# A change to a kernel

A Trainium2 kernel in raw Bass. Each change is traced through the code before it is run; then its result is given, and at the end why.

## The inputs

From the reference program:

~~~python
D_MODEL = 1024
BATCH = 1
SEQ = 256
DEPTH = 2
N_A_LAYERS = DEPTH // 2
N_B_LAYERS = DEPTH - N_A_LAYERS
N_DENSE = (DEPTH + 1) // 2
N_MOE = DEPTH // 2
DN_HEADS = 8
DN_DK = 128
DN_DV = 128
DN_CONV = 4
DN_CHUNK = 64
SW_Q_HEADS = 16
SW_KV_HEADS = 4
SW_HEAD_DIM = 64
SW_WINDOW = 128
SW_BLOCK = 128
D_FF = 2816
N_EXPERTS = 8
TOP_K = 2
D_EXPERT = 2816
DEEP_ALPHA = (2 * DEPTH) ** 0.25
DEEP_BETA = (8 * DEPTH) ** -0.25
LN_EPS = 1e-5
RMS_EPS = 1e-6
kernel_name = "yoco_deltanet_swa_sink_alibi_moe_deepnorm"
_drawn_inputs = setup_inputs
def setup_inputs(seed: int = 0) -> dict:
    key = jax.random.key(seed)
    ks = jax.random.split(key, 20)
    f32 = jnp.float32
    D = D_MODEL
    def nrm(k, shape, scale):
        return jax.random.normal(k, shape, f32) * scale
    dn_in_width = 2 * DN_HEADS * DN_DK + 2 * DN_HEADS * DN_DV + 2 * DN_HEADS
    dt = jnp.exp(jax.random.uniform(ks[3], (N_A_LAYERS, DN_HEADS), f32,
                                    math_log(1e-3), math_log(1e-1)))
    dt_bias = dt + jnp.log(-jnp.expm1(-dt))
    n_kv = SW_KV_HEADS * SW_HEAD_DIM
    w_k = nrm(ks[7], (D, n_kv), D ** -0.5)
    w_v = nrm(ks[8], (D, n_kv), D ** -0.5 * DEEP_BETA)
    return {
        "x": jax.random.normal(ks[0], (BATCH, SEQ, D), f32),
        "dn_w_in": nrm(ks[1], (N_A_LAYERS, D, dn_in_width), D ** -0.5),
        "dn_conv_w": nrm(ks[2], (N_A_LAYERS, DN_CONV, 2 * DN_HEADS * DN_DK + DN_HEADS * DN_DV), DN_CONV ** -0.5),
        "dn_a_log": jnp.log(jax.random.uniform(ks[4], (N_A_LAYERS, DN_HEADS), f32, 1.0, 16.0)),
        "dn_dt_bias": dt_bias,
        "dn_norm_w": 1.0 + nrm(ks[5], (N_A_LAYERS, DN_DV), 0.02),
        "dn_w_out": nrm(ks[6], (N_A_LAYERS, DN_HEADS * DN_DV, D), (DN_HEADS * DN_DV) ** -0.5 * DEEP_BETA),
        "w_kv_shared": jnp.concatenate([w_k, w_v], axis=1),
        "sw_w_q": nrm(ks[9], (N_B_LAYERS, D, SW_Q_HEADS * SW_HEAD_DIM), D ** -0.5),
        "sw_sinks": nrm(ks[10], (N_B_LAYERS, SW_Q_HEADS), 1.0),
        "sw_w_out": nrm(ks[11], (N_B_LAYERS, SW_Q_HEADS * SW_HEAD_DIM, D), (SW_Q_HEADS * SW_HEAD_DIM) ** -0.5 * DEEP_BETA),
        "ffn_w_gu": nrm(ks[12], (N_DENSE, D, 2 * D_FF), D ** -0.5),
        "ffn_w_down": nrm(ks[13], (N_DENSE, D_FF, D), D_FF ** -0.5 * DEEP_BETA),
        "moe_w_router": nrm(ks[14], (N_MOE, D, N_EXPERTS), D ** -0.5),
        "moe_w_gu": nrm(ks[15], (N_MOE, N_EXPERTS, D, 2 * D_EXPERT), D ** -0.5),
        "moe_w_down": nrm(ks[16], (N_MOE, N_EXPERTS, D_EXPERT, D), D_EXPERT ** -0.5 * DEEP_BETA),
        "ln_g": 1.0 + nrm(ks[17], (DEPTH, 2, D), 0.02),
        "ln_b": nrm(ks[18], (DEPTH, 2, D), 0.02),
    }
def setup_inputs(seed=0):
    import zlib
    import numpy as np
    out = dict(_drawn_inputs(seed))
    spreads = {}
    factors = {'dn_norm_w': 8.0, 'sw_sinks': 4.658}
    for name, (base, spread) in spreads.items():
        noise = np.random.default_rng([zlib.crc32(name.encode()), seed]).standard_normal(out[name].shape)
        drawn = base * np.exp(spread * noise) if base else spread * noise
        out[name] = __import__('jax').numpy.asarray(drawn.astype(out[name].dtype))
    for name, factor in factors.items():
        out[name] = (out[name] * factor).astype(out[name].dtype)
    return out
~~~

## The kernel

This version passes the check below. Parts that the changes do not touch are left out, as marked.

~~~python
from contextlib import ExitStack
import concourse.bass as bass
from concourse import mybir
ALU = mybir.AluOpType
ACT = mybir.ActivationFunctionType
AX = mybir.AxisListType
F32 = mybir.dt.float32
F32R = mybir.dt.float32r
U32 = mybir.dt.uint32
I32 = mybir.dt.int32
P = 128
BIG = 1.0e30
# ... lines 13 to 16 left out
def trunk(nc, x_in, w_in, conv_w, a_log, dt_bias, norm_w, w_out, w_kv, w_q, sinks, w_o, w_gu, w_down,
          w_router, moe_gu, moe_down, ln_g, ln_b, out):
    _, T, D = x_in.shape
    NB = T // P
    KD = D // P
# ... lines 22 to 26 left out
    HKV = 4
# ... lines 28 to 52 left out
    with ctx:
# ... lines 54 to 73 left out
        ps = ctx.enter_context(nc.psum_tensor("ps", [P, 8, 512], F32))
# ... lines 75 to 120 left out
        with ExitStack() as a:
            kT2 = sb("kT2", [P, HKV, 2, T], where=a)
            vB = sb("vB", [P, NB, HKV * HD], where=a)
            qT = sb("qT", [P, KD, T], where=a)
# ... lines 125 to 157 left out
        row = sb("row", [P, 6, NB, 1], I32)
# ... lines 159 to 161 left out
        before = sb("before", [P, E, E])
# ... lines 163 to 197 left out
        o_mm, o_sq, o_ms, o_rms, o_done = (sem(f"o_{n}") for n in ("mm", "sq", "ms", "rms", "done"))
# ... lines 199 to 201 left out
        kB_act, kB_dve, vB_here, qB_here = sem("kB_act"), sem("kB_dve"), sem("vB_here"), sem("qB_here")
# ... lines 203 to 242 left out
        def _(sp_):
            def load(j, it, src, view, **dims):
# ... lines 245 to 247 left out
                for half in range(2):
                    if len(dst.shape) == 4:
                        d, s = dst[:, :, half, :], src[:, :, half, :]
                    else:
                        k = slice(half * dst.shape[1] // 2, (half + 1) * dst.shape[1] // 2)
# ... lines 253 to 309 left out
        def _(pool):
# ... lines 311 to 355 left out
            for gr in range(4):
                s = slice(4 * gr, 4 * gr + 4)
# ... lines 358 to 360 left out
            for gr in range(4):
                s = slice(4 * gr, 4 * gr + 4)
# ... lines 363 to 371 left out
            for gr in range(4):
                s = slice(4 * gr, 4 * gr + 4)
# ... lines 374 to 412 left out
            link(pool.memset(kT2[64:128, :, 0, :], 0.0))
            link(pool.memset(kT2[0:64, :, 1, :], 0.0))
# ... lines 415 to 467 left out
        def _(act):
# ... lines 469 to 540 left out
            for gr in range(4):
                s = slice(4 * gr, 4 * gr + 4)
# ... lines 543 to 575 left out
            for q in range(4, 4 * 7):
                s = slice(4 * (q % 4), 4 * (q % 4) + 4)
# ... lines 578 to 639 left out
            for m in range(2):
                copy(kT2[0:64, 2 * m, 0, :], ps[0:64, m, 0:T]).then_inc(kB_act, 1)
                copy(kT2[64:128, 2 * m, 1, :], ps[0:64, m, 0:T]).then_inc(kB_act, 1)
            cut_hi(U_KV + 1 + AHEAD)
            def queries(u):
                used(U_Q + u)
                for m in range(2):
                    copy(qT[:, 2 * u + m, :], ps[:, Q_BANK[u % 2], m * T:(m + 1) * T],
# ... lines 648 to 780 left out
        def _(dve):
# ... lines 782 to 848 left out
            half = slice(0, UNIT // 2), slice(UNIT // 2, UNIT)
# ... lines 850 to 904 left out
            for gr in range(4):
                s = slice(4 * gr, 4 * gr + 4)
# ... lines 907 to 912 left out
            for gr in range(4):
                s = slice(4 * gr, 4 * gr + 4)
# ... lines 915 to 926 left out
            for i in range(8):
                gr, hs = i % 4, slice(4 * (i % 2), 4 * (i % 2) + 4)
# ... lines 929 to 939 left out
            def decayed(gr):
                s = slice(4 * gr, 4 * gr + 4)
# ... lines 942 to 945 left out
            def join(q):
                s = slice(4 * (q % 4), 4 * (q % 4) + 4)
# ... lines 948 to 977 left out
            def mean_square(gr):
                b, hs = gr // 2, slice(4 * (gr % 2), 4 * (gr % 2) + 4)
                dve.wait_ge(o_sq, gr + 1)
                s = slice(4 * gr, 4 * gr + 4)
                dve.scalar_tensor_tensor(out=ms[:, s], in0=ms[:, s], scalar=1.0 / DK, in1=ss[:, 0, hs, b],
                                         op0=ALU.mult, op1=ALU.add).then_inc(o_ms, 1)
            def gated(gr):
                dve.wait_ge(o_rms, gr + 1)
                for i in range(4):
                    n_ = 4 * gr + i
                    h = 4 * (gr % 2) + i
                    last = dve.scalar_tensor_tensor(out=Tm[:, n_, :], in0=ps[:, O_BANK[gr], i * P:(i + 1) * P],
                                                    scalar=fo[:, n_:n_ + 1], in1=zn[:, gr // 2, h * P:(h + 1) * P],
                                                    op0=ALU.mult, op1=ALU.mult)
                last.then_inc(o_done, 1)
            dve.wait_ge(zn_done, 2)
            mean_square(0)
            mean_square(1)
            gated(0)
            gated(1)
            mean_square(2)
            turn(1, (0, 1))
            gated(2)
            mean_square(3)
            gated(3)
            turn(1, (2, 3))
            for u in range(2):
                cut_lo(U_OUT + u + AHEAD)
            norm(0, 0, U_OUT + 3)
            turn(2)
            for u in range(2, 4):
                cut_lo(U_OUT + u + AHEAD)
            def ffn_rest(c):
                dve.wait_ge(ffn_hi, c + 1)
                s = slice(2 * c, 2 * c + 2)
                dve.tensor_tensor(hT_lo[:, s, :], hf[:, c % 2, :].rearrange("p (m t) -> p m t", m=2),
                                  hT_hi[:, s, :].bitcast(F32), ALU.subtract).then_inc(ffn_lo, 1)
            def add_part(c, t):
                dve.wait_ge(ffn_part, 2 * c + t + 1)
                if t == 0 and c >= 1:
                    dve.wait_ge(ffn_silu, c)
                if t == 1 and c >= 1:
                    dve.wait_ge(ffn_act, c)
                bank = 4 * (c % 2) + 2 * t
                dve.tensor_tensor(whole[:, t, :].rearrange("p (m t) -> p m t", m=2), ps[:, bank:bank + 2, 0:T],
                                  part[:, t, :].rearrange("p (m t) -> p m t", m=2), ALU.add).then_inc(ffn_sum, 1)
            for c in range(FC):
                cut_lo(U_GU + 2 * c + AHEAD)
                add_part(c, 0)
                if c >= 1:
                    ffn_rest(c - 1)
                cut_lo(U_GU + 2 * c + 1 + AHEAD)
                add_part(c, 1)
                dve.wait_ge(ffn_sum, 2 * c + 2)
                dve.wait_ge(ffn_silu, c + 1)
                if c >= 2:
                    dve.wait_ge(ffn_lo, c - 1)
                dve.tensor_tensor(hf[:, c % 2, :], whole[:, 1, :], sg[:, c % 2, :], ALU.mult).then_inc(ffn_act, 1)
            ffn_rest(FC - 1)
            for u in range(FC - 2):
                cut_lo(U_DOWN + u + AHEAD)
            norm(1, 4, U_DOWN + FC - 1)
            turn(3)
            for u in range(FC - 2, FC):
                cut_lo(U_DOWN + u + AHEAD)
            cut_lo(U_KV + AHEAD)
            used(U_KV)
            for m in range(2):
                dve.tensor_copy(kT2[0:64, 2 * m + 1, 0, :], ps[64:128, m, 0:T]).then_inc(kB_dve, 1)
                dve.tensor_copy(kT2[64:128, 2 * m + 1, 1, :], ps[64:128, m, 0:T]).then_inc(kB_dve, 1)
            cut_lo(U_KV + 1 + AHEAD)
            used(U_KV + 1)
            dve.tensor_copy(vB[:, :, :], ps[:, 6:8, 0:HKV * HD]).then_inc(vB_here, 1)
            dve.wait_ge(sink_here, 16)
            dve.wait_ge(consts, 4)
            def scores(gi):
                st = gi % 2
                dve.wait_ge(sc_mm, gi + 1)
                if gi >= 3:
                    dve.wait_ge(pt_mm, 3 * (gi - 2))
                for i in range(GQ):
                    slope = 2.0 ** (-8.0 * (GQ * gi + i + 1) / HQ)
# ... lines 1060 to 1066 stand in the diff
                link(dve.tensor_reduce(smax[:, st, 0, :], sS[:, gi % 3, :, 0:P], AX.X, ALU.max))
                step(dve.tensor_reduce(smax[:, st, 1, :], sS[:, gi % 3, :, P:3 * P], AX.X, ALU.max))
                skb = sk[:, GQ * gi:GQ * gi + GQ].unsqueeze(1).to_broadcast([P, NB, GQ])
                step(dve.tensor_tensor(smax[:, st, :, :], smax[:, st, :, :], skb, ALU.max))
                link(dve.tensor_scalar(nmax[:, st, :, :], smax[:, st, :, :], -1.0, None, ALU.mult))
                dve.tensor_tensor(ske[:, st, :, :], skb, smax[:, st, :, :], ALU.subtract).then_inc(sc_max, 1)
            def probs(gi):
                st = gi % 2
                dve.wait_ge(sc_exp, gi + 1)
                step(dve.tensor_tensor(ssum[:, st, :, :], ssum[:, st, :, :], ske[:, st, :, :], ALU.add))
                step(dve.reciprocal(sinv[:, st, :, :], ssum[:, st, :, :]))
                dve.tensor_tensor(sS[:, gi % 3, :, 0:P], sS[:, gi % 3, :, 0:P], over(sinv[:, st, 0, :]), ALU.mult)
                dve.tensor_tensor(sS[:, gi % 3, :, P:3 * P], sS[:, gi % 3, :, P:3 * P], over(sinv[:, st, 1, :], 2 * P),
                                  ALU.mult).then_inc(sc_prob, 1)
            def attended(gi):
                dve.wait_ge(pv_hi, gi + 1)
                s = slice(2 * gi, 2 * gi + 2)
                dve.tensor_tensor(oT_lo[:, s, :], ps[:, 6, :].rearrange("p (k t) -> p k t", k=2),
                                  oT_hi[:, s, :].bitcast(F32), ALU.subtract).then_inc(pv_lo, 1)
            cut_lo(U_Q + 0 + AHEAD)
            scores(0)
            cut_lo(U_Q + 1 + AHEAD)
            scores(1)
            probs(0)
            cut_lo(U_Q + 2 + AHEAD)
            scores(2)
            probs(1)
            attended(0)
            scores(3)
            probs(2)
            attended(1)
            probs(3)
            attended(2)
            cut_lo(U_Q + 3 + AHEAD)
            cut_lo(U_O + 0 + AHEAD)
            attended(3)
            cut_lo(U_O + 1 + AHEAD)
            norm(2, 0, U_O + 3)
            dve.wait_ge(turned, 20)
            dve.tensor_copy(xT_part(xTf, 3), ps[:, 7, :].rearrange("p (k t) -> p k t", k=4)).then_inc(xT_dve, 1)
            each = [P, NB, E]
            square = [P, NB * E, E]
            other = lgs[:, :, :].unsqueeze(2).to_broadcast([P, NB, E, E])
            own = lgs[:, :, :].unsqueeze(3).to_broadcast([P, NB, E, E])
            def by_block(t):
                return t.rearrange("p (b e) f -> p b e f", b=NB)
            dve.wait_ge(consts, 3)
            dve.wait_ge(lg_mm, 2)
            step(dve.tensor_copy(lgs[:, :, :], ps[:, 4, 0:NB * E].rearrange("p (b e) -> p b e", b=NB)))
            link(dve.tensor_tensor(by_block(tied[:, :, :]), other, own, ALU.is_equal))
            link(dve.tensor_tensor(by_block(beaten[:, :, 0:E]), other, own, ALU.is_gt))
            settle()
            step(dve.tensor_tensor(by_block(beaten[:, :, E:2 * E]), by_block(tied[:, :, :]),
                                   before[:, :, :].unsqueeze(1).to_broadcast([P, NB, E, E]), ALU.mult))
            step(dve.tensor_reduce(rank[:, :, :], by_block(beaten[:, :, :]), AX.X, ALU.add))
            dve.tensor_scalar(sel[:, :, :], rank[:, :, :], 2.0, None, ALU.is_lt).then_inc(sel_here, 1)
            dve.wait_ge(sel_here, 1)
            dve.wait_ge(pos_mm, 1)
            step(dve.tensor_tensor(place[:, :, :], ps[:, 5, 0:NB * E].rearrange("p (b e) -> p b e", b=NB), sel[:, :, :], ALU.mult))
            for b in range(NB):
                last = dve.tensor_scalar(oneh[:, b, :], iota[:, :], place[:, b, 0:1], None, ALU.is_equal)
            last.then_inc(oneh_here, 1)
            cut_lo(U_O + 2 + AHEAD)
            def route():
                for i in range(2):
                    link(dve.tensor_scalar(pick[:, i, :, :], rank[:, :, :], float(i), None, ALU.is_equal))
                where = rowno[:, 0, :].rearrange("p (b e) -> p b e", b=NB)
                link(dve.tensor_tensor(where, place[:, :, :], first_row[:, :].unsqueeze(1).to_broadcast(each), ALU.add))
                link(dve.tensor_tensor(stored[:, 0, :, :], place[:, :, :], last_place[:, :].unsqueeze(1).to_broadcast(each), ALU.is_le))
                link(dve.tensor_scalar(stored[:, 1, :, :], place[:, :, :], float(P), None, ALU.is_gt))
                settle()
                step(dve.tensor_tensor(rowno[:, 1:3, :], stored[:, :, :, :].rearrange("p q b e -> p q (b e)"),
                                       rowno[:, 0:1, :].to_broadcast([P, 2, NB * E]), ALU.mult))
                link(dve.tensor_tensor(prow[:, :, :, :].rearrange("p (q i) b e -> p q i (b e)", i=2),
                                       pick[:, :, :, :].rearrange("p i b e -> p i (b e)").unsqueeze(1).to_broadcast([P, 3, 2, NB * E]),
                                       rowno[:, :, :].unsqueeze(2).to_broadcast([P, 3, 2, NB * E]), ALU.mult))
                for i in range(2):
                    link(dve.tensor_tensor(top[:, i, :, :], pick[:, i, :, :], lgs[:, :, :], ALU.mult))
                dve.wait_ge(pos_mm, 2)
                link(dve.tensor_reduce(cmax[:, :], ps[:, 4, 2 * E:3 * E], AX.X, ALU.max))
# ... lines 1147 to 1238 left out
            def add_spread(n_, b, i):
                dve.wait_ge(spread, n_)
                c = slice(512 * i, 512 * i + 512)
# ... lines 1242 to 1262 left out
        def _(pe):
            def mm(dst, lhsT, rhs, start, stop):
                return pe.matmul(dst, lhsT, rhs, start=start, stop=stop)
# ... lines 1266 to 1286 left out
            def to_channels(j, banks, turned_now=None, halves_of=range(2)):
# ... lines 1288 to 1291 left out
                for m in halves_of:
                    dst = banks[m]
                    c = slice(m * P, m * P + P)
# ... lines 1295 to 1306 left out
            def to_tokens(units, k0, nk, first, final, dsts, a_hi, a_lo, norm_follows=False, need=None):
                width = dsts[0][0].shape[1]
                for b in range(NB):
                    t = slice(b * P, b * P + P)
# ... lines 1311 to 1406 left out
            for gr in range(4):
# ... lines 1408 to 1413 left out
                t = slice(P * (gr // 2), P * (gr // 2) + P)
# ... lines 1415 to 1431 left out
            def second(q):
# ... lines 1433 to 1435 left out
                for i in range(4):
                    n_ = 4 * (q % 4) + i
                    c = slice(i * P, (i + 1) * P)
# ... lines 1439 to 1452 left out
            pe.wait_ge(kscaled, 2)
            def group(bank, products, s):
                for i in range(4):
                    for n_, (lhsT, rhs) in enumerate(products(i)):
                        last = mm(ps[:, bank, i * P:(i + 1) * P], lhsT, rhs, n_ == 0, n_ == len(products(i)) - 1)
                last.then_inc(s, 1)
            for hh in range(2):
                group(hh, lambda i: [(Nm[:, 4 * hh + i, :], vb[:, 0, 4 * hh + i, :])], scan_mm)
            for hh in range(2):
                group(2 + hh, lambda i: [(kt[:, 1, 4 * hh + i, :], Nm[:, H + 4 * hh + i, :])], scan_mm)
            for hh in range(2):
                pe.wait_ge(scan_ev, hh + 1)
                group(4 + hh, lambda i: [(kt[:, 0, 4 * hh + i, :], vb[:, 0, 4 * hh + i, :])], scan_mm)
            for hh in range(2):
                group(6 + hh, lambda i: [(DT[:, 4 * hh + i, :], vb[:, 0, 4 * hh + i, :])], o_mm)
            for hh in range(2):
                pe.wait_ge(scan_ev, 4 + hh + 1)
                group(hh, lambda i: [(Nm[:, H + 4 * hh + i, :], vb[:, 1, 4 * hh + i, :]),
                                     (W_[:, 4 * hh + i, :], S_[:, 4 * hh + i, :])], scan_mm)
            def turn_out(groups):
                turn(1, lambda b, k: Tm[:, b * H + k, :], lambda s: pe.wait_ge(o_done, s + 1), groups)
            for hh in range(2):
                pe.wait_ge(scan_ev, 6 + hh + 1)
                pe.wait_ge(qg_here, 1)
                group(2 + hh, lambda i: [(conv[:, 4 * hh + i, P:T], S_[:, 4 * hh + i, :]),
                                         (DT[:, H + 4 * hh + i, :], vb[:, 1, 4 * hh + i, :])], o_mm)
                if hh == 0:
                    turn_out((0, 1))
            def project_out_block(u, b):
                ready(U_OUT + u)
                w_hi = slot(hi, U_OUT + u).rearrange("p (k n) -> p k n", k=2)
                w_lo = slot(lo, U_OUT + u).rearrange("p (k n) -> p k n", k=2)
                t = slice(b * P, b * P + P)
                for kk in range(2):
                    k = 2 * u + kk
                    for n_, (a, w) in enumerate(((out_hi, w_hi), (out_hi, w_lo), (out_lo, w_hi))):
                        for i in range(2):
                            last = mm(ps[:, 2 * b + i, :], a[:, k, t], w[:, kk, i * 512:(i + 1) * 512], k == 0 and n_ == 0, False)
                if b == NB - 1:
                    last.then_inc(unit_used, 1)
            pe.wait_ge(turn_lo, 4 + 2)
            project_out_block(0, 0)
            turn_out((2, 3))
            project_out_block(1, 0)
            turned_in(1)
            project_out_block(0, 1)
            project_out_block(1, 1)
            to_tokens([U_OUT + 2, U_OUT + 3], 4, 2, False, True, halves(0), out_hi, out_lo, True)
            turn_x(2, 1)
            def both_parts(j, bank, turned_now):
                ready(j)
                w_hi = slot(hi, j).rearrange("p (k n) -> p k n", k=KD)
                w_lo = slot(lo, j).rearrange("p (k n) -> p k n", k=KD)
                for m in range(2):
                    c = slice(m * P, m * P + P)
                    for k in range(KD):
                        if m == 0 and k % 4 == 0 and turned_now is not None:
                            pe.wait_ge(turn_lo, 4 * turned_now + 3 + k // 4)
                        mm(ps[:, bank + m, :], w_hi[:, k, c], xT_both[:, k, :, :].rearrange("p q t -> p (q t)"), k == 0, False)
                        last = mm(ps[:, bank + m, 0:T], w_lo[:, k, c], xT_hi[:, k, :], False, k == KD - 1)
                last.then_inc(unit_used, 1)
            for c in range(FC):
                if c >= 2:
                    pe.wait_ge(ffn_act, c - 1)
                for t in range(2):
                    both_parts(U_GU + 2 * c + t, 4 * (c % 2) + 2 * t, 2 if (c, t) == (0, 0) else None)
            pe.wait_ge(ffn_act, FC - 1)
            for u in range(FC - 2):
                pe.wait_ge(ffn_lo, u + 1)
                to_tokens([U_DOWN + u], 2 * u, 2, u == 0, False, halves(4), hT_hi, hT_lo)
            pe.wait_ge(ffn_lo, FC)
            to_tokens([U_DOWN + FC - 2, U_DOWN + FC - 1], 2 * (FC - 2), 2, False, True, halves(4), hT_hi, hT_lo, True)
            turn_x(3, 2)
            to_channels(U_KV, [ps[:, m, 0:T] for m in range(2)], 3)
            to_tokens([U_KV + 1], 0, KD, True, True, [[ps[:, 6 + b, 0:HKV * HD]] for b in range(NB)], xT_hi, xT_lo)
            def queries(gi, halves_of=range(2)):
                if gi >= 2:
                    pe.wait_ge(qB_here, 2 * gi - 2)
                to_channels(U_Q + gi, [ps[:, Q_BANK[gi % 2], m * T:(m + 1) * T] for m in range(2)], None, halves_of)
            def scores(gi, heads=range(GQ)):
                pe.wait_ge(qB_here, 2 * gi + 2)
# ... lines 1534 to 1543 stand in the diff
                if r == 0:
                    pe.wait_ge(sc_prob, gi + 1)
                n_ = 3 * gi + r
                if n_ >= 2:
                    pe.wait_ge(pt_taken, n_ - 1)
                for q in range(4):
                    i, c = (q, 0) if r == 0 else (2 * r - 2 + q // 2, 1 + q % 2)
                    last = pe.transpose(ps[:, 4 + n_ % 2, q * P:(q + 1) * P], sS[:, gi % 3, i, c * P:(c + 1) * P], ident[:, :])
                last.then_inc(pt_mm, 1)
            def values(gi, r):
                pe.wait_ge(pt_taken, 3 * gi + r + 1)
                if gi and r == 0:
                    pe.wait_ge(pv_lo, gi)
                v = slice(gi * HD, (gi + 1) * HD)
                for i in range(GQ) if r == 0 else (2 * r - 2, 2 * r - 1):
                    o = 64 * (i % 2)
                    c = (i // 2) * T
                    if r == 0:
                        mm(ps[o:o + 64, 6, c:c + P], vB[:, 0, v], pT[:, i, :], True, True)
                    else:
                        mm(ps[o:o + 64, 6, c + P:c + T], vB[:, 0, v], pT[:, 4 + 2 * i, :], True, False)
                        last = mm(ps[o:o + 64, 6, c + P:c + T], vB[:, 1, v], pT[:, 5 + 2 * i, :], False, True)
                if r == 2:
                    last.then_inc(pv_mm, 1)
            def middle(gi):
                values(gi, 0)
                turn_probs(gi, 2)
                values(gi, 1)
            def begin(gi):
                turn_probs(gi, 0)
                turn_probs(gi, 1)
            def project_out(u, b, kk):
                if (b, kk) == (0, 0):
                    pe.wait_ge(pv_lo, u + 1)
                    ready(U_O + u)
                w_hi = slot(hi, U_O + u).rearrange("p (k n) -> p k n", k=2)
                w_lo = slot(lo, U_O + u).rearrange("p (k n) -> p k n", k=2)
                t = slice(b * P, b * P + P)
                k = 2 * u + kk
                for n_, (a, w) in enumerate(((oT_hi, w_hi), (oT_hi, w_lo), (oT_lo, w_hi))):
                    for i in range(2):
                        last = mm(ps[:, 2 * b + i, :], a[:, k, t], w[:, kk, i * 512:(i + 1) * 512], k == 0 and n_ == 0, False)
                if (b, kk) == (1, 1):
                    last.then_inc(unit_used, 1)
            pe.wait_ge(kB_act, 4)
            pe.wait_ge(kB_dve, 4)
            queries(0)
            queries(1, (0,))
            pe.wait_ge(vB_here, 1)
            pe.wait_ge(consts, 4)
            scores(0)
            queries(1, (1,))
            queries(2, (0,))
            scores(1)
            queries(2, (1,))
            queries(3, (0,))
            scores(2)
            begin(0)
            queries(3, (1,))
            middle(0)
            scores(3, (0, 1))
            values(0, 2)
            scores(3, (2, 3))
            begin(1)
            pe.wait_ge(qB_here, 8)
            project_out(0, 0, 0)
            middle(1)
            project_out(0, 0, 1)
            values(1, 2)
            pe.wait_ge(sc_bias, 4)
            project_out(0, 1, 0)
            begin(2)
            project_out(0, 1, 1)
            middle(2)
            project_out(1, 0, 0)
            values(2, 2)
            project_out(1, 0, 1)
            begin(3)
            project_out(1, 1, 0)
            middle(3)
# ... lines 1624 to 1667 left out
            def experts(p):
# ... lines 1669 to 1689 left out
                def turn_of(it, final):
                    for b in range(2):
                        s = E * p + b + 2 * it
                        for l in range(PER_E):
# ... lines 1694 to 1717 left out
                            else:
# ... lines 1719 to 1725 left out
                                if p == 0 and final and b == 1 and l == PER_E - 1:
                                    last_unit(w_hi, w_lo)
                                    continue
# ... lines 1729 to 1775 left out
~~~

## The check

Each version is built for the chip and then run in the instruction-level simulator with its race detector on. The run must end, and the outputs must be finite and agree with the reference within bounds. A version can fail by a data race, a semaphore race, a deadlock, NaN or inf, wrong values, a read of memory that it has not written, or a refusal by the build. The simulator fills memory that was never written with NaN and refuses most reads of bytes that still belong to an earlier tile. The race detector takes semaphore waits and drains, with what follows from them, as order. Queue order serves between TensorE's matmuls and transposes, except in the row-tile case below; on another engine it does not order a compute instruction's write after an earlier compute instruction's read, whatever the distance. It also counts as data races, when nothing orders them, two engines on one PSUM bank and 32-partition quadrant, reads included; two matmuls from different row tiles of one tiling mode into one bank and quadrant; and two Pool instructions in which different Q7 cores both read or both write the same 16 partitions, the cores being counted from each operand's start partition. A wait on an engine's compute instruction covers its earlier compute instructions. Most reads of SBUF or PSUM bytes last written under another tensor's name are refused, padding included.

## Change 1, to the kernel above

~~~diff
--- before.py
+++ after.py
@@ -1060,7 +1060,7 @@
                     dve.scalar_tensor_tensor(out=sS[:, gi % 3, i, 0:P], in0=dist[:, 0:P], scalar=-slope,
                                              in1=ps[:, 7, i * P:(i + 1) * P], op0=ALU.mult, op1=ALU.add)
                     last = dve.scalar_tensor_tensor(out=sS[:, gi % 3, i, P:3 * P], in0=dist[:, P:3 * P], scalar=-slope,
-                                                    in1=ps[:, 2 + i // 2, (i % 2) * T:(i % 2) * T + T],
+                                                    in1=ps[:, 2 + i % 2, (i // 2) * T:(i // 2) * T + T],
                                                     op0=ALU.mult, op1=ALU.add)
                 last.then_inc(sc_bias, 1)
                 dve.wait_ge(sc_bias, gi + 1)
@@ -1534,10 +1534,10 @@
                 if gi:
                     pe.wait_ge(sc_bias, gi)
                 for i in heads:
-                    q = qT[:, 2 * gi + i // 2, :]
-                    k = kT2[:, gi, i % 2, :]
-                    mm(ps[:, 7, i * P:(i + 1) * P], q[:, 0:P], k[:, 0:P], True, True)
-                    last = mm(ps[:, 2 + i // 2, (i % 2) * T:(i % 2) * T + T], q[:, P:T], k, True, True)
+                    r = slice(64 * (i % 2), 64 * (i % 2) + 64)
+                    mm(ps[:, 2 + i % 2, (i // 2) * T:(i // 2) * T + T], qT[r, 2 * gi + i // 2, P:T], kT2[r, gi, i % 2, :], True, True)
+                for i in heads:
+                    last = mm(ps[:, 7, i * P:(i + 1) * P], qT[:, 2 * gi + i // 2, 0:P], kT2[:, gi, i % 2, 0:P], True, True)
                 if GQ - 1 in heads:
                     last.then_inc(sc_mm, 1)
             def turn_probs(gi, r):
~~~

### Trace

1. The hunks in order.
 - Vector `scores(gi)`: `in1` for the second query block changes from bank `2 + i // 2`, column `(i % 2) * T`, to bank `2 + i % 2`, column `(i // 2) * T`. Output `sS`, `dist` and `sc_bias` stay.
 - TensorE `scores(gi, heads)`: the one loop becomes two. The first writes banks 2 and 3 with `qT[r, ...]` and `kT2[r, ...]`, `r` being 64 partitions. The second writes bank 7 with all 128 partitions. `sc_mm` is now on the last bank-7 product.

2. Do writer and reader agree on addresses? With T = 256, heads 0, 1, 2, 3 go to (bank 2, 0:256), (bank 3, 0:256), (bank 2, 256:512), (bank 3, 256:512). The DVE expression is `ps[:, 2 + i % 2, (i // 2) * T:(i // 2) * T + T]`, the same four places. Each fits its 512-column bank, and no two overlap. Bank 7 is `i * P:(i + 1) * P` on both sides, unchanged.

3. Is contracting over 64 partitions the same sum? For even i, `kT2[:, gi, 0, :]` has keys in 0:64, and `pool.memset(kT2[64:128, :, 0, :], 0.0)` zeroes the rest. For odd i, slot 1 has keys in 64:128, with `pool.memset(kT2[0:64, :, 1, :], 0.0)`. `r` is 0:64 for even i and 64:128 for odd i, so exactly the zero half is dropped. For head 3 of gi = 1, the operands are `qT[64:128, 3, 128:256]` and `kT2[64:128, 1, 1, :]`, as the key copies fill them. Values are preserved. The bank-7 products keep the full contraction and still meet the zeros.

4. Are the operands legal? `lhsT` is [64, 128] and `rhs` is [64, 256], both starting at the same partition, 0 or 64. The Trainium skill's TensorE page allows row positions at 0/32/64/96, taken from where the operands start. The output has 128 partitions and 256 fp32 columns. `q` and `k` are gone and the new lines do not use them; `last` is bound in the second loop for both `(0, 1)` and `(2, 3)`.

5. Do two row tiles meet in one bank? Products at rows 0:64 and rows 64:128 may run at once, and queue order does not protect them. Even heads write only bank 2, always from row tile 0. Odd heads write only bank 3, always from row tile 64. Under the old bank mapping heads 0 and 1 would have shared bank 2; the new index `2 + i % 2` separates them. Bank 7 is written only by the full-height products here.

6. What of other users of banks 2 and 3?
 - Between groups: `pe.wait_ge(sc_bias, gi)` precedes both loops. For gi = 1 it needs the bias pass of gi = 0 finished, and that pass itself waited for `sc_mm`. For gi = 3 it needs 3.
 - In the split group 3, heads (0, 1) write columns 0:256 of both banks and 0:256 of bank 7; `values(0, 2)` writes bank 6; heads (2, 3) write the rest. DVE waits for `sc_mm` at 4, which only the second call raises, so it reads no bank between the halves.
 - `project_out(0, 1, 0)` writes banks 2 and 3 with full-height products, after `pe.wait_ge(sc_bias, 4)`; hence all narrow products are finished and read. `project_out(0, 0, ...)` uses banks 0 and 1.
 - For gi = 0 the same three banks are written behind the same waits as before, only in another order. The printed FFN users of banks 2 and 3 were drained by `add_part` through `ffn_sum` and `ffn_act`. `Q_BANK` and the banks of `turn_x` are in left-out lines.

7. Does `sc_mm` still cover the narrow products? The increment is on the bank-7 product of head 3, last in program order. The same TensorE page states that matmuls start and end in program order, tiles included. DVE's `dve.wait_ge(sc_mm, gi + 1)` therefore covers banks 2 and 3.

8. Could accumulate bits spoil a result? Every product is start and stop in one, so a later start in the bank clears bits but not data. Head 2's start clears bank 2's bits while head 0's finished scores keep their values. The PSUM page says only bits are cleared.

9. Are the inputs ready? `pe.wait_ge(qB_here, 2 * gi + 2)` stands before both loops; `kB_act` 4 and `kB_dve` 4 come before the first call. The zeros are ordered by the waits in front of `scores(0)`, `consts` 4 among them; the bank-7 products alone now need them.

10. Weighing: no fault turned up. The riskiest new access is the concurrent pair of 64-row products, closed by `ps[:, 2 + i % 2, ...]`, which gives each row tile its own bank. What remains open is only how left-out users of banks 2 and 3 are ordered before group 0. A pass is forecast.

Verdict before the run: it passes the check (chance of passing: 90 in 100).

### Result

The version passed the check. It also gave the right result on a Trainium2 chip.

## Why change 1 passed

A near version failed with a data race:

~~~text
PsumBankConflict: PSUM bank conflict (core 0): PE WRITE(ps) and the earlier PE WRITE(ps) both use PSUM bank 7, partitions 0-31, and nothing orders them: the earlier instruction is PE instruction #2436 and engine PE is only synchronized with PE instructions through #2411. PSUM collision: two Tensor Engine matmuls from different row tiles (stationary operands at SBUF partitions 0 and 64, tiling mode 64x128) write the same PSUM bank quadrant (partitions 0-127 and 0-127) without ordering. The PE array runs different row tiles of one tiling mode concurrently; on trn2 this is NRT error 1004 (PSUM_COLLISION) at 4 or more fp32 columns per matmul and silently wrong sums at 1-2 columns.
[cut]
~~~

From that version to this one:

~~~diff
--- before.py
+++ after.py
@@ -1534,14 +1534,9 @@
                 if gi:
                     pe.wait_ge(sc_bias, gi)
-                for i, b in ((0, 0), (1, 1), (0, 1), (1, 0), (2, 1), (3, 0), (3, 1), (2, 0)):
-                    if i not in heads:
-                        continue
+                for i in heads:
                     r = slice(64 * (i % 2), 64 * (i % 2) + 64)
-                    q = qT[r, 2 * gi + i // 2, b * P:(b + 1) * P]
-                    k = kT2[r, gi, i % 2, :]
-                    if b == 0:
-                        last = mm(ps[:, 7, i * P:(i + 1) * P], q, k[:, 0:P], True, True)
-                    else:
-                        last = mm(ps[:, 2 + i % 2, (i // 2) * T:(i // 2) * T + T], q, k, True, True)
+                    mm(ps[:, 2 + i % 2, (i // 2) * T:(i // 2) * T + T], qT[r, 2 * gi + i // 2, P:T], kT2[r, gi, i % 2, :], True, True)
+                for i in heads:
+                    last = mm(ps[:, 7, i * P:(i + 1) * P], qT[:, 2 * gi + i // 2, 0:P], kT2[:, gi, i % 2, 0:P], True, True)
                 if GQ - 1 in heads:
                     last.then_inc(sc_mm, 1)
~~~

The easy place to break is the pair of row tiles that the narrow products introduce. `r = slice(64 * (i % 2), 64 * (i % 2) + 64)` puts even heads at SBUF partition 0 and odd heads at 64. By the message and the PSUM page, matmuls from different row tiles of one tiling mode may run at once and must not write one bank and quadrant together; queue order does not help.

Two choices keep this right. `ps[:, 2 + i % 2, ...]` gives row 0 bank 2 and row 64 bank 3, and the DVE read uses the same address. Bank 7, shared by all four heads, is written with `qT[:, 2 * gi + i // 2, 0:P]` and `kT2[:, gi, i % 2, 0:P]`, 128 partitions each, so only one row tile writes it.

The near version narrowed bank 7 as well: its `b == 0` branch used the same `r`. Heads 0 and 1 then wrote `ps[:, 7, ...]` from partitions 0 and 64. The message names bank 7, those two start partitions and mode 64x128; the columns were disjoint, which does not help. Its banks 2 and 3 already had the split. Which heads were #2436 and the later write is not printed; heads 0 and 1 are likely.

Values hold because the dropped half of `kT2` is the half set to 0.0.

The trace in hindsight. The forecast was right. Step 5 decided it: separate banks for the narrow products, full height for bank 7. The near run supports the bank-7 half of that step; the alternative of both row tiles in bank 2, as the old index would have given, is not run. Step 9 rested on left-out lines: that the waits, `consts` 4 among them, cover the Pool memsets depends on what `link` increments. Step 6 left open the users of `Q_BANK` and `turn_x`. The simulator pass settles both doubts for this build under the detector; the chip run gave the right result.

To carry over. When a matmul's contraction is cut to half the partitions, list for each PSUM bank and 32-partition quadrant which row tiles write it; a bank and quadrant that several heads share in one tiling mode must keep one row tile, whatever columns they use, unless something orders the writes.
